# A change to a kernel

A Trainium2 kernel in Tile. Each change is traced through the code before it is run; then its result is given, and at the end why.

## The reference

~~~python
import numpy as np
def setup_inputs():
    batch, seq, hidden, n_heads = (16, 512, 768, 12)
    head_dim = hidden // n_heads
    return {'x': np.random.randn(batch, seq, hidden).astype(np.float32), 'weight': np.random.randn(hidden, hidden).astype(np.float32), 'cos': np.random.randn(seq, head_dim).astype(np.float32), 'sin': np.random.randn(seq, head_dim).astype(np.float32), 'n_heads': n_heads}
def reference(x: np.ndarray, weight: np.ndarray, cos: np.ndarray, sin: np.ndarray, n_heads: int) -> np.ndarray:
    batch, seq, hidden = x.shape
    head_dim = hidden // n_heads
    y = np.matmul(x, weight)
    y = y.reshape(batch, seq, n_heads, head_dim)
    y1, y2 = (y[..., :head_dim // 2].copy(), y[..., head_dim // 2:].copy())
    cos_exp = cos[np.newaxis, :, np.newaxis, :].copy()
    sin_exp = sin[np.newaxis, :, np.newaxis, :].copy()
    cos1, cos2 = (cos_exp[..., :head_dim // 2].copy(), cos_exp[..., head_dim // 2:].copy())
    sin1, sin2 = (sin_exp[..., :head_dim // 2].copy(), sin_exp[..., head_dim // 2:].copy())
    out1 = y1 * cos1 - y2 * sin1
    out2 = y2 * cos2 + y1 * sin2
    out = np.concatenate([out1, out2], axis=-1)
    return out.reshape(batch, seq, hidden).astype(np.float32)
import numpy as _np_drawn
_drawn = setup_inputs
def setup_inputs():
    _np_drawn.random.seed(54217700)
    return _drawn()
~~~

## The kernel

This version passes the check below.

~~~python
from contextlib import ExitStack
import numpy as np
import concourse.bass as bass
import concourse.tile as tile
from concourse import mybir
from concourse.bass import ds, ts
from concourse._compat import with_exitstack
FP32 = mybir.dt.float32
FP16 = mybir.dt.float16
MULT = mybir.AluOpType.mult
ADD = mybir.AluOpType.add
@with_exitstack
def kernel_body(
    ctx: ExitStack,
    tc: tile.TileContext,
    x: bass.AP,
    weight: bass.AP,
    cos: bass.AP,
    sin: bass.AP,
    n_heads: int,
    out: bass.AP,
):
    nc = tc.nc
    P = nc.NUM_PARTITIONS
    B, S, H = x.shape
    NH = int(n_heads)
    D = H // NH
    HD = D // 2
    R = 32
    NQ = P // R
    NT = H // (2 * P)
    SB = S // P
    NP = B * SB // 2
    CHUNKS = [(t, e) for t in range(NT) for e in range(2)]
    AHEAD = 7
    ALONE = 4
    BLOCKS = (8, 11, 14, 17, 20, 22, 24, 26, 28, 30)
    def where(n, s):
        return 2 * (n // SB) + s, n % SB
    konst = ctx.enter_context(tc.tile_pool(name="konst", bufs=1))
    ident = konst.tile([P, P], FP16)
    cold = konst.tile([P, 512], FP16)
    sin_sb = konst.tile([P, SB, D], FP32)
    csn = konst.tile([P, 2, SB, D], FP32)
    w_raw = konst.tile([P, NT, 2, H], FP32)
    w_sb = konst.tile([P, NT, 2, H], FP16)
    xpool = ctx.enter_context(tc.tile_pool(name="xpool", bufs=8))
    bpool = ctx.enter_context(tc.tile_pool(name="bpool", bufs=2))
    cpool = ctx.enter_context(tc.tile_pool(name="cpool", bufs=6))
    tpool = ctx.enter_context(tc.tile_pool(name="tpool", bufs=11))
    rpool = ctx.enter_context(tc.tile_pool(name="rpool", bufs=3))
    opool = ctx.enter_context(tc.tile_pool(name="opool", bufs=6))
    pt_pool = ctx.enter_context(tc.tile_pool(name="pt", bufs=2, space=bass.MemoryType.PSUM))
    py_pool = ctx.enter_context(tc.tile_pool(name="py", bufs=2, space=bass.MemoryType.PSUM))
    cold_ps = pt_pool.tile([P, 512], FP32, tag="pt", name="cold_ps")
    xss, x16, xTT, psys, tqs, ovs = {}, {}, {}, {}, {}, {}
    def copy(eng, o, i_):
        if eng is nc.scalar:
            eng.copy(out=o, in_=i_)
        else:
            eng.tensor_copy(out=o, in_=i_)
    def load(n, s):
        b, r = where(n, s)
        xss[n, s] = xpool.tile([P, H], FP32, tag="xs", name="xs")
        nc.sync.dma_start(
            out=xss[n, s], in_=x[b].rearrange("(p r) h -> r p h", r=SB)[r]
        )
    def load_pair(n):
        if n >= NP:
            return
        if n not in BLOCKS:
            load(n, 0)
            load(n, 1)
            return
        b, r = where(n, 0)
        xb = bpool.tile([P, 2, H], FP32, tag="xb", name="xb")
        src = x[b : b + 2].rearrange("b (j a r) (q k) -> r q a (b j) k", r=SB, a=R, q=NQ)
        dst = xb.rearrange("p s (j k) -> p (s j) k", j=NQ)
        for q in (0, 2, 1, 3):
            nc.sync.dma_start(out=dst[ts(q, R)], in_=src[r, q])
        xss[n, 0], xss[n, 1] = xb[:, 0], xb[:, 1]
    wv = weight.rearrange("(p t e) n -> t e p n", t=NT, e=2)
    def load_w(t, e):
        nc.sync.dma_start(out=w_raw[:, t, e], in_=wv[t, e])
    def cast_w(t, e):
        nc.vector.tensor_copy(out=w_sb[:, t, e], in_=w_raw[:, t, e])
    def cast(n, s, eng):
        xc = cpool.tile([P, H], FP16, tag="xc", name="xc")
        x16[n, s] = xc
        src = xss.pop((n, s))
        if n in BLOCKS:
            src = src.rearrange("p (j a t e) -> p t (j a) e", j=NQ, t=NT, e=2)
        else:
            src = src.rearrange("p (m t e) -> p t m e", t=NT, e=2)
        copy(eng, xc.rearrange("p (t m e) -> p t m e", t=NT, e=2), src)
    def transpose(n, s, eng):
        xc = x16.pop((n, s)).rearrange("p (t m e) -> p t e m", t=NT, e=2)
        pt = pt_pool.tile([P, NT, 2, P], FP16, tag="pt", name="pt")
        for t, e in CHUNKS:
            nc.tensor.transpose(pt[:, t, e, :], xc[:, t, e, :], ident)
        xT = tpool.tile([P, NT, 2, P], FP16, tag="xT", name="xT")
        copy(eng, xT, pt)
        xTT[n, s] = xT
    def transpose_blocks(n, s):
        xT = tpool.tile([P, NT, P, 2], FP16, tag="xT", name="xT")
        nc.vector.transpose(
            out=xT.bitcast(FP32).rearrange("p t m e -> p (t m e)"),
            in_=x16.pop((n, s)).bitcast(FP32),
        )
        xTT[n, s] = xT.rearrange("p t m e -> p t e m")
    def psum(n, s):
        if n < NP - ALONE:
            if n not in psys:
                psys[n] = py_pool.tile([P, 3, 512], FP32, tag="psy", name="psy")
                if n < 2:
                    nc.tensor.matmul(
                        psys[n][:, 1], cold[:, 0:P], cold, start=True, stop=False
                    )
            cut = 512 if s == 0 else 256
            return [
                (psys[n][:, s, ds(s * 256, cut)], 0, cut, n < 2 and s == 1),
                (psys[n][:, s + 1, 0 : H - cut], cut, H, n < 2 and s == 0),
            ]
        if (n, s) not in psys:
            if (2 * (n - NP + ALONE) + s) % 3 == 1:
                psys[n, s] = [
                    pt_pool.tile([P, 512], FP32, tag="pt", name="psz") for _ in (0, 1)
                ]
            else:
                ps = py_pool.tile([P, 3, 512], FP32, tag="psy", name="psy")
                psys[n, s] = [ps[:, 0], ps[:, 1]]
        lo, hi = psys[n, s]
        return [(lo, 0, 512, False), (hi[:, 0 : H - 512], 512, H, False)]
    def mm(n, s, t, e):
        for ps, lo, hi, joined in psum(n, s):
            nc.tensor.matmul(
                ps,
                xTT[n, s][:, t, e, :],
                w_sb[:, t, e, lo:hi],
                start=((t, e) == CHUNKS[0] and not joined),
                stop=((t, e) == CHUNKS[-1] and not (joined and s == 0)),
            )
    def rope(n, c0, c1, ps):
        r = n % SB
        nh = (c1 - c0) // D
        if n not in tqs:
            tqs[n] = rpool.tile([P, 2, 2 * H], FP32, tag="tq", name="tq")
            ovs[n] = opool.tile([P, 2 * H], FP32, tag="ov", name="ov")
        nc.vector.tensor_tensor(
            out=tqs[n][:, :, c0:c1].rearrange("p j (h d) -> p j h d", d=D),
            in0=ps.rearrange("p (h d) -> p h d", d=D)
            .unsqueeze(1).broadcast_to((P, 2, nh, D)),
            in1=csn[:, :, r, :].unsqueeze(2).broadcast_to((P, 2, nh, D)),
            op=MULT,
        )
    def add(n, c0, c1, eng):
        w = c1 - c0
        tq = tqs[n][:, :, ds(c0, w)]
        eng.tensor_tensor(
            out=ovs[n][:, ds(c0, w)].rearrange("p (h t d) -> p h t d", t=2, d=HD),
            in0=tq[:, 0].rearrange("p (h t d) -> p h t d", t=2, d=HD),
            in1=tq[:, 1].rearrange("p (h t d) -> p h t d", t=2, d=HD)[:, :, ::-1, :],
            op=ADD,
        )
    def rope_pair(n, step=2 * H):
        ps = psys[n].rearrange("p b n -> p (b n)")
        for c in range(0, 2 * H, step):
            rope(n, c, c + step, ps[:, ds(c, step)])
            add(n, c, c + step, nc.gpsimd)
    def rope_alone(n, s):
        for ps, lo, hi, _ in psum(n, s):
            rope(n, s * H + lo, s * H + hi, ps)
    def rope_last(n, s):
        (ps, _, cut, _), (pz, _, _, _) = psum(n, s)
        c0, c1, c2 = s * H, s * H + cut, (s + 1) * H
        rope(n, c1, c2, pz)
        add(n, c1, c2, nc.gpsimd)
        nh = cut // D
        q = tqs[n][:, 1, c0:c1]
        ph = ps.rearrange("p (h d) -> p h d", d=D)
        for o, j in ((q.rearrange("p (h d) -> p h d", d=D), 1), (ph, 0)):
            nc.vector.tensor_tensor(
                out=o, in0=ph, op=MULT,
                in1=csn[:, j, n % SB, :].unsqueeze(1).broadcast_to((P, nh, D)),
            )
        nc.vector.tensor_tensor(
            out=ovs[n][:, c0:c1].rearrange("p (h t d) -> p h t d", t=2, d=HD),
            in0=ps.rearrange("p (h t d) -> p h t d", t=2, d=HD),
            in1=q.rearrange("p (h t d) -> p h t d", t=2, d=HD)[:, :, ::-1, :],
            op=ADD,
        )
        store(n, nc.sync, c0, c1)
        store(n, nc.scalar, c1, c2)
    def store(n, eng, c0=0, c1=2 * H):
        b, r = where(n, 0)
        dst = out.rearrange("b (p r) h -> r p b h", r=SB)[r, :, b : b + 2]
        src = ovs[n].rearrange("p (b h) -> p b h", b=2)
        if c1 - c0 < 2 * H:
            s = c0 // H
            dst = dst[:, s, c0 - s * H : c1 - s * H]
            src = src[:, s, c0 - s * H : c1 - s * H]
        eng.dma_start(out=dst, in_=src)
    def warm(k):
        for _ in range(k):
            nc.tensor.matmul(cold_ps, cold[:, 0:P], cold, start=True, stop=True)
    ctx.enter_context(tc.manual_schedule())
    id_dram = nc.inline_tensor(np.eye(P, dtype=np.float16), name="identity")
    nc.vector.memset(cold, 0.0)
    nc.scalar.dma_start(out=ident, in_=id_dram.ap())
    for n in (0, 1):
        load_pair(n)
    for t, e in CHUNKS:
        load_w(t, e)
    nc.sync.dma_start(out=csn[:, 0], in_=cos.rearrange("(p r) d -> p r d", r=SB))
    nc.sync.dma_start(out=sin_sb, in_=sin.rearrange("(p r) d -> p r d", r=SB))
    for n in range(2, AHEAD):
        load_pair(n)
    done = {"cast": 4, "turn": 4}
    def upto(what, k):
        k += min(6, max(0, k - 31) // 4)
        while done[what] < min(k, 2 * NP):
            n, s = divmod(done[what], 2)
            done[what] += 1
            if what == "cast":
                cast(n, s, nc.scalar)
            elif n in BLOCKS:
                transpose_blocks(n, s)
            else:
                transpose(n, s, nc.scalar)
    warm(10)
    cast(0, 0, nc.vector)
    cast(0, 1, nc.scalar)
    transpose(0, 0, nc.vector)
    warm(2)
    transpose(0, 1, nc.scalar)
    cast(1, 0, nc.vector)
    cast(1, 1, nc.scalar)
    warm(2)
    transpose(1, 0, nc.vector)
    warm(2)
    transpose(1, 1, nc.scalar)
    for k, c in enumerate(CHUNKS):
        cast_w(*c)
        mm(0, 0, *c)
        mm(0, 1, *c)
        if k > 0:
            mm(1, 0, *CHUNKS[k - 1])
    nc.vector.tensor_copy(out=csn[:, 1, :, 0:HD], in_=sin_sb[:, :, HD:D])
    nc.vector.tensor_scalar_mul(
        out=csn[:, 1, :, HD:D], in0=sin_sb[:, :, 0:HD], scalar1=-1.0
    )
    rope_pair(0)
    upto("cast", 6)
    mm(1, 0, *CHUNKS[-1])
    upto("turn", 5)
    for c in CHUNKS:
        mm(1, 1, *c)
    upto("cast", 7)
    upto("turn", 6)
    upto("cast", 8)
    rope_pair(1)
    for n in range(2, NP):
        load_pair(n + AHEAD - 2)
        for s in (0, 1):
            for c in CHUNKS:
                mm(n, s, *c)
            upto("turn", 2 * n + s + 3)
            upto("cast", 2 * n + s + 5)
            if n >= NP - ALONE:
                if (n, s) != (NP - 1, 1):
                    rope_alone(n, s)
                    add(n, s * H, (s + 1) * H, nc.gpsimd)
                    store(n, nc.scalar, s * H, (s + 1) * H)
        if n < NP - ALONE:
            if n >= 3:
                store(n - 3, nc.scalar)
            rope_pair(n, H if n == NP - ALONE - 1 else 2 * H)
        if n == NP - ALONE - 1:
            for m in (n - 2, n - 1, n):
                store(m, nc.scalar)
    rope_last(NP - 1, 1)
_INS = ['x', 'weight', 'cos', 'sin', 'n_heads']
_OUTS = [((16, 512, 768), 'float32')]
_NUMBERS = {'n_heads': 12}
def kernel(**inputs):
    import numpy as _np
    import concourse.bacc as _bacc
    import concourse.tile as _tile
    from concourse import mybir as _mybir
    from concourse.bass_utils import run_bass_kernel_spmd as _run
    nc = _bacc.Bacc("TRN2", target_bir_lowering=False, num_devices=1)
    arrays, args = {}, []
    for name in _INS:
        if name in _NUMBERS:
            args.append(_NUMBERS[name])
            continue
        a = _np.ascontiguousarray(inputs[name])
        if a.dtype.kind in "iu":
            a = a.astype(_np.int64)
        arrays[f"in_{name}_dram"] = a
        args.append(nc.dram_tensor(f"in_{name}_dram", a.shape, _mybir.dt.from_np(a.dtype), kind="ExternalInput").ap())
    for i, (shape, dtype) in enumerate(_OUTS):
        dt = _mybir.dt.from_np(_np.dtype(dtype))
        args.append(nc.dram_tensor(f"out_{i}_dram", shape, dt, kind="ExternalOutput").ap())
    with _tile.TileContext(nc) as tc:
        kernel_body(tc, *args)
    r = _run(nc, [arrays], core_ids=[0])
    got = tuple(r.results[0][f"out_{i}_dram"] for i in range(len(_OUTS)))
    return got[0]
~~~

## The check

Each version is built for the chip and then run in the instruction-level simulator with its race detector on. The run must end, and the outputs must be finite and agree with the reference within bounds. A version can fail by a data race, a semaphore race, a deadlock, NaN or inf, wrong values, a read of memory that it has not written, or a refusal by the build. The simulator fills memory that was never written with NaN and refuses most reads of bytes that still belong to an earlier tile. Tile gives a tile its slot at its first write; tiles of one tag take their slots in the order in which the code first writes them, while other ready work may be reordered; a deadlock over slots is found when the kernel is built. The race detector takes semaphore waits and drains, with what follows from them, as order. Queue order serves between TensorE's matmuls and transposes, except in the row-tile case below; on another engine it does not order a compute instruction's write after an earlier compute instruction's read, whatever the distance. It also counts as data races, when nothing orders them, two engines on one PSUM bank and 32-partition quadrant, reads included; two matmuls from different row tiles of one tiling mode into one bank and quadrant; and two Pool instructions in which different Q7 cores both read or both write the same 16 partitions, the cores being counted from each operand's start partition. A wait on an engine's compute instruction covers its earlier compute instructions. Most reads of SBUF or PSUM bytes last written under another tensor's name are refused, padding included.

## Change 1, to the kernel above

~~~diff
--- before.py
+++ after.py
@@ -34,7 +34,7 @@
     CHUNKS = [(t, e) for t in range(NT) for e in range(2)]
     AHEAD = 7
     ALONE = 4
-    BLOCKS = (8, 11, 14, 17, 20, 22, 24, 26, 28, 30)
+    BLOCKS = range(7, NP - 2, 2)
     def where(n, s):
         return 2 * (n // SB) + s, n % SB
     konst = ctx.enter_context(tc.tile_pool(name="konst", bufs=1))
@@ -45,7 +45,7 @@
     w_raw = konst.tile([P, NT, 2, H], FP32)
     w_sb = konst.tile([P, NT, 2, H], FP16)
     xpool = ctx.enter_context(tc.tile_pool(name="xpool", bufs=8))
-    bpool = ctx.enter_context(tc.tile_pool(name="bpool", bufs=2))
+    bpool = ctx.enter_context(tc.tile_pool(name="bpool", bufs=3))
     cpool = ctx.enter_context(tc.tile_pool(name="cpool", bufs=6))
     tpool = ctx.enter_context(tc.tile_pool(name="tpool", bufs=11))
     rpool = ctx.enter_context(tc.tile_pool(name="rpool", bufs=3))
@@ -66,19 +66,18 @@
             out=xss[n, s], in_=x[b].rearrange("(p r) h -> r p h", r=SB)[r]
         )
     def load_pair(n):
-        if n >= NP:
-            return
-        if n not in BLOCKS:
-            load(n, 0)
-            load(n, 1)
-            return
+        for s in (0, 1):
+            if n < NP and n not in BLOCKS:
+                load(n, s)
+    def load_quarters(n, quarters):
         b, r = where(n, 0)
-        xb = bpool.tile([P, 2, H], FP32, tag="xb", name="xb")
+        if quarters[0] == 0:
+            xss[n] = bpool.tile([P, 2, H], FP32, tag="xb", name="xb")
+            xss[n, 0], xss[n, 1] = xss[n][:, 0], xss[n][:, 1]
         src = x[b : b + 2].rearrange("b (j a r) (q k) -> r q a (b j) k", r=SB, a=R, q=NQ)
-        dst = xb.rearrange("p s (j k) -> p (s j) k", j=NQ)
-        for q in (0, 2, 1, 3):
-            nc.sync.dma_start(out=dst[ts(q, R)], in_=src[r, q])
-        xss[n, 0], xss[n, 1] = xb[:, 0], xb[:, 1]
+        dst = xss[n].rearrange("p s (j k) -> p (s j) k", j=NQ)
+        for q in quarters:
+            nc.scalar.dma_start(out=dst[ts(q, R)], in_=src[r, q])
     wv = weight.rearrange("(p t e) n -> t e p n", t=NT, e=2)
     def load_w(t, e):
         nc.sync.dma_start(out=w_raw[:, t, e], in_=wv[t, e])
@@ -216,8 +215,10 @@
     for n in range(2, AHEAD):
         load_pair(n)
     done = {"cast": 4, "turn": 4}
+    def goal(k):
+        return k + min(6, max(0, k - 31) // 4)
     def upto(what, k):
-        k += min(6, max(0, k - 31) // 4)
+        k = goal(k)
         while done[what] < min(k, 2 * NP):
             n, s = divmod(done[what], 2)
             done[what] += 1
@@ -227,6 +228,8 @@
                 transpose_blocks(n, s)
             else:
                 transpose(n, s, nc.scalar)
+    def cast_in(m):
+        return next(n for n in range(NP) if goal(2 * n + 6) > 2 * m)
     warm(10)
     cast(0, 0, nc.vector)
     cast(0, 1, nc.scalar)
@@ -271,13 +274,16 @@
                     rope_alone(n, s)
                     add(n, s * H, (s + 1) * H, nc.gpsimd)
                     store(n, nc.scalar, s * H, (s + 1) * H)
+        for m in BLOCKS:
+            for lead, quarters in ((3, (0, 2)), (2, (1, 3))):
+                if n == cast_in(m) - lead:
+                    load_quarters(m, quarters)
         if n < NP - ALONE:
-            if n >= 3:
-                store(n - 3, nc.scalar)
+            store(n - 2, nc.sync)
             rope_pair(n, H if n == NP - ALONE - 1 else 2 * H)
         if n == NP - ALONE - 1:
-            for m in (n - 2, n - 1, n):
-                store(m, nc.scalar)
+            for m in (n - 1, n):
+                store(m, nc.sync)
     rope_last(NP - 1, 1)
 _INS = ['x', 'weight', 'cos', 'sin', 'n_heads']
 _OUTS = [((16, 512, 768), 'float32')]
~~~

### Trace

1. The hunks, in order.
   - `BLOCKS` becomes `range(7, NP - 2, 2)`. With NP = 16·4/2 = 32 that is 7, 9, …, 29, twelve pairs.
   - `bpool` goes from 2 to 3 slots of tag `xb`, 6144 bytes each.
   - `load_pair` skips block pairs. `load_quarters` fills an `xb` tile in two calls on `nc.scalar`, keeping the tile under `xss[n]`.
   - `goal(k)` is factored out of `upto`, and `cast_in(m)` is added.
   - The loop calls `load_quarters` 3 and 2 iterations before `cast_in(m)`. Full-pair stores move to `nc.sync` and to lag 2, and the tail stores two pairs.

2. Space per partition. konst holds 256 + 1024 + 1024 + 2048 + 18432 + 9216 = 32000. xpool is 24576, bpool 18432, cpool 9216, tpool 16896, rpool 36864 and opool 36864. The sum is 174848, against about 212992 usable. PSUM is unchanged at 2 + 6 = 8 banks.

3. Is every block loaded before its cast in program order? The casts run through `upto("cast", 2 * n + s + 5)`, whose greatest argument in iteration n is 2n+6. `goal` adds nothing up to k = 34. It then gives 36→37, 38→39, 40→42, 42→44, 44→47, 46→49, 48→52, 50→54, 52→57 and 54→59.
   - `cast_in` for m = 7, 9, …, 29 is therefore 5, 7, 9, 11, 13, 15, 16, 18, 19, 21, 23, 24.
   - First halves are issued at the end of iterations 2, 4, 6, 8, 10, 12, 13, 15, 16, 18, 20, 21, and second halves one iteration later.
   - The earliest is n = 2, the first trip of the loop, so pair 7 is not missed. For m = 7, quarters (0, 2) go out at n = 2, (1, 3) at n = 3, and index 14 is cast at n = 5. For m = 29 the numbers are 21, 22 and 24.
   - No cast can come before iteration `cast_in(m)`, because `goal` never decreases and `cast_in` picks the first n. All four quarters are written before either cast.

4. Do the quarters reach the right tile? In iteration 13 m = 17 gets its second half and m = 19 its first. Each call goes through its own `xss[n]`, and only `quarters[0] == 0` allocates. `xss.pop((n, s))` removes the tuple keys only, so the integer key stays harmless. The partitions are 0–31 and 64–95, then 32–63 and 96–127, together all 128 over both s.

5. Can three `xb` slots deadlock? The tile of m takes the slot of m−6, which is freed after both casts of m−6.
   - Middle case: m = 23 is loaded at n = 16. Pair 17 has indices 34 and 35, both below the 37 reached at n = 15.
   - Tight case: m = 25 is loaded at n = 18. Pair 19 has index 39, which `goal(38)` = 39 does not cover, so it is cast in iteration 17, still earlier.
   - Last case: m = 29 is loaded at n = 21. Pair 23's index 47 is cast by n = 20, where `goal(46)` = 49.
   - Every release precedes the load in program order, so the ACT queue never waits on its own later instruction.

6. Is the reuse ordered, now that the issuing queue and the reading engine are both ACT? The new DMA overwrites what ACT casts read, and issue alone does not prove that those reads ended. The semaphores here are Tile's, which records write-after-read dependencies by tile and treats an engine and its sequencer as separate processors. No hand-written wait was removed. The casts likewise depend on the DMA completions.

7. Data mapping. `src[r, q]` gives (a, (b j), k). The b stride is 512·H, equal to 4 times the j stride of 128·H, so the grouping is a single stride for any r. Odd pairs give r = 1 or 3, and nothing in the expression depends on r's parity. The cast, the 32×32 transpose and the weight view are unchanged. A plain fp32 copy is legal on the ACT queue, since the Trainium skill's DMA page gives plain transfers to SP or ACT.

8. The `xs` tag changes membership: pairs 0–6, then 8, 10, …, 28, 30, 31. Each pair takes the slots of the fourth pair before it.
   - The preamble loads of pairs 4, 5 and 6 wait on casts of 0, 1 and 2. Those casts are on DVE and ACT and need only earlier loads; pair 2's come from `upto("cast", 6)`.
   - Pair 8 at n = 3 needs pair 3, cast before the loop. Pair 10 at n = 5 needs pair 4, cast at n = 2. Pair 16 at n = 11 needs pair 8, cast by n = 6.
   - Pair 30 is loaded at the start of n = 25 and its index 60 is cast there by `goal(55)` = 61. Pair 31 is loaded at n = 26, and index 62 is cast by `goal(57)` = 63 in the same iteration, after the load.

9. Can stores on `nc.sync` close a cycle with loads behind them? `store(n - 2, nc.sync)` waits for Pool's add of pair n−2. That needs its rope and matmuls, and the DVE block transposes queued ahead. All of these precede the store in program order, as do the loads they need. `load_pair(n + 5)` is issued before the store in each iteration. No edge runs to a later sync instruction.

10. Store coverage. Iterations 2 to 27 store pairs 0 to 25, and the tail at n = 27 stores 26 and 27. The alone branch stores 28 to 31 except (31, 1), which `rope_last` stores. The old tail of three pairs matched the old lag of 3. With six `ov` slots, pair n reuses pair n−6, stored at iteration n−4.

11. The PE path now transposes pair 30 as well. Index 60 is turned at n = 26 (`goal(55)` = 61) and index 63 at n = 27 (`goal(58)` = 64). The `psz` tiles of tag `pt` first appear at (28, 1), so no transpose wants a `pt` slot after they begin. For `xT`, the furthest turn at (n, s) is index 2n+s+8, reusing index 2n+s−3, whose matmuls are already written. For `xc`, the cast target exceeds the turn target by at most 3, within six slots.

12. Weighing. No step leaves a fault. The riskiest new access is the ACT-queue DMA refilling an `xb` slot that ACT has just read. Tile's tracked release closes it, and both casts of m−6 are always at least one iteration earlier. The next riskiest is the load-before-cast order, closed by `if n == cast_in(m) - lead` with leads 3 and 2. The forecast is a pass with the same values as before.

Verdict before the run: it passes the check (chance of passing: 90 in 100).

### Result

The version passed the check. It also gave the right result on a Trainium2 chip.

## Why change 1 passed

A near version deadlocked:

~~~text
DeadlockException: Deadlock detected!
Tile xb_1053 (needed by I-1054, InstDMACopy from kernel.py::80) is waiting for a slot of tag 'xb' (without tag= or offset=, a tile's tag is its name) of pool 'bpool' (bufs=2); all of that tag's slots are held by xb_1001, xb_900.
If the tiles on a line above must be live at the same time, raise bufs= for their tag or give some of them another tag.
  line 311, in kernel: with _tile.TileContext(nc) as tc:
~~~

From that version to this one:

~~~diff
--- before.py
+++ after.py
@@ -46,5 +46,5 @@
     w_sb = konst.tile([P, NT, 2, H], FP16)
     xpool = ctx.enter_context(tc.tile_pool(name="xpool", bufs=8))
-    bpool = ctx.enter_context(tc.tile_pool(name="bpool", bufs=2))
+    bpool = ctx.enter_context(tc.tile_pool(name="bpool", bufs=3))
     cpool = ctx.enter_context(tc.tile_pool(name="cpool", bufs=6))
     tpool = ctx.enter_context(tc.tile_pool(name="tpool", bufs=11))
~~~

The weakest place is the refill of an `xb` slot. `load_quarters` issues its copies with `nc.scalar.dma_start`, and the block pairs' casts run on `nc.scalar` too, so a load that needs a cast written later waits on its own queue.

Pair 19 gets its tile in iteration 13, pair 21 in 15 and pair 23 in 16, because `cast_in` gives 16, 18 and 19 and the lead is 3. When pair 23's tile is first written, the casts have reached `goal(38)` = 39, so indices 0 to 38 are done. Index 39, the second half of pair 19, is cast only in iteration 17.

With `bufs=2` pair 23 needs pair 19's slot, whose last reader stands behind the load. The near version's message fits: `xb_1053` waits while `xb_1001` and `xb_900` hold both slots. Likely these are pairs 23, 21 and 19; the message gives no pair numbers.

`bufs=3` gives pair 23 the slot of pair 17, whose index 35 was cast in iteration 15 (`goal(36)` = 37). Pair 25, loaded in 18, takes pair 19's slot after the cast in 17; pair 29, loaded in 21, takes pair 23's, finished in 20. The rule, from the code and the message: under `tc.manual_schedule()`, where a tile's first write and the last reader of the tile whose slot it takes are on the same queue, the write must come after that reader.

The trace in hindsight. The forecast was right. Step 5 decided it: it took the slot of m−6 and showed each release at least one iteration before the load. Its "tight case" names the very cast, index 39 in iteration 17, that the two-slot version lacked when pair 23 was loaded. The pass settles the doubts on slot order for `xs`, `xb`, `xT`, `xc` and `ov`, and on the stores moved to `nc.sync`. Step 6 rested on Tile's tracking of the refill after the ACT reads, which no printed line spells out; the simulator and the chip run both came out right.

To carry over. When loads are moved onto the queue of the engine that reads them, or issued further ahead on it, find for each tile the last reader of the tile `bufs` earlier and check that it is written before the load, above all where the prefetch distance grows along the loop.
